# A change to a kernel

A Trainium2 kernel in raw Bass. Each change is traced through the code before it is run; then its result is given, and at the end why.

## The inputs

From the reference program:

~~~python
D_MODEL = 1024
BATCH = 1
SEQ = 256
DEPTH = 2
NORM_EPS = 1e-6
ROPE_THETA = 500000.0
A_HEADS = 4
A_HEAD_DIM = 64
A_WIDTH = A_HEADS * A_HEAD_DIM
A_DECAY_LORA = 64
A_ICLR_LORA = 64
A_GATE_LORA = 160
A_GN_EPS = 64e-5
A_SIZES = (A_WIDTH, A_WIDTH, A_WIDTH, A_DECAY_LORA, A_ICLR_LORA, A_GATE_LORA)
A_PROJ = sum(A_SIZES)
B_HEADS = 4
B_HEAD_DIM = 64
B_WIDTH = B_HEADS * B_HEAD_DIM
B_ROT_DIM = B_HEAD_DIM // 4
B_PATTERNS = ((128, 1), (512, 4), (2048, 16))
B_BLOCK = 128
B_PROJ = 3 * B_WIDTH
C_HEADS = 4
C_NOPE_DIM = 128
C_ROPE_DIM = 64
C_V_DIM = 128
C_Q_LORA = 256
C_KV_LORA = 128
C_WIDTH = C_HEADS * C_V_DIM
C_Q_BLOCK = 128
C_PROJ = C_Q_LORA + C_KV_LORA + C_ROPE_DIM
MIX_WIDTH = A_WIDTH + B_WIDTH + C_WIDTH
P_TOTAL = A_PROJ + B_PROJ + C_PROJ
D_FF = ((8 * D_MODEL + 767) // 768) * 256
GRID_W = 64
CTX_LEN = 256
N_MIXERS = 2
N_HEADS = 8
N_KV_HEADS = 2
HEAD_DIM = D_MODEL // N_HEADS
KV_REP = N_HEADS // N_KV_HEADS
Q_BLOCK = 128
WINDOW = 128
RMS_EPS = 1e-6
def setup_inputs(seed=0):
    out = dict(first_inputs(seed))
    for name, value in second_inputs(seed + 1).items():
        if name != "x":
            out[name + "_2"] = value
    return out
def setup_inputs(seed=0):
    import zlib
    import numpy as np
    out = dict(_drawn_inputs(seed))
    spreads = {}
    factors = {'a_decay_up': 4.263,
     'a_k_k': 5.293,
     'a_k_a': 4.251,
     'a_ln_w': 4.844,
     'a_ln_b': 4.436,
     'c_q_norm_g': 7.952,
     'c_kv_norm_g': 6.126,
     'norm1_gain_2': 8.0,
     'norm2_gain_2': 4.331,
     'q_norm_gain_2': 8.0,
     'k_norm_gain_2': 8.0,
     'attn_sinks_2': 8.0}
    for name, (base, spread) in spreads.items():
        noise = np.random.default_rng([zlib.crc32(name.encode()), seed]).standard_normal(out[name].shape)
        drawn = base * np.exp(spread * noise) if base else spread * noise
        out[name] = __import__('jax').numpy.asarray(drawn.astype(out[name].dtype))
    for name, factor in factors.items():
        out[name] = (out[name] * factor).astype(out[name].dtype)
    return out
~~~

## The kernel

This version passes the check below. Parts that the changes do not touch are left out, as marked.

~~~python
import math
from contextlib import ExitStack, contextmanager
import numpy as np
import concourse.bass as bass
from concourse import mybir
F32 = mybir.dt.float32
U32 = mybir.dt.uint32
I32 = mybir.dt.int32
ALU = mybir.AluOpType
ACT = mybir.ActivationFunctionType
AX = mybir.AxisListType.X
ds = bass.ds
P = 128
DEPTH = 2
SEQ = 256
TT = SEQ // P
# ... lines 17 to 34 left out
FF_TILES = D_FF // P
N_HEADS, N_KV, HEAD_DIM = 8, 2, 128
# ... lines 37 to 45 left out
WSLOTS = 3
# ... lines 47 to 112 left out
def chain(eng, own):
    counts = {}
    def link(ins, sem=own):
        counts[id(sem)] = counts.get(id(sem), 0) + 1
        ins.then_inc(sem, 1)
        eng.wait_ge(sem, counts[id(sem)])
    return link
# ... lines 120 to 122 left out
def stage(m, names, buffers=()):
    nc, own, names = m.nc, m.nc.next_id(), names.split()
    first = m.sem_first[m.stages % 2]
    assert len(names) <= STAGE_SEMS
    with ExitStack() as ctx:
        s = Names({n: nc.alloc_semaphore(f"{n}_{own}", num=first + i) for i, n in enumerate(names)})
        b = Names({n: ctx.enter_context(nc.sbuf_tensor(f"{n}_{own}", shape, dt)) for n, shape, dt in buffers})
        yield m.block, s, b
        m.stages += 1
        def join(eng):
            eng.drain().then_inc(m.joined, 1)
            eng.wait_ge(m.joined, JOINING * m.stages)
        @m.block.tensor
        def _(pe):
            join(pe)
        @m.block.scalar
        def _(act):
            join(act)
        @m.block.vector
        def _(v):
            join(v)
        @m.block.sync
        def _(sp):
            join(sp)
            sp.sem_clear(range(first, first + len(names)))
        for n in names:
            nc.release_semaphore(s[n])
# ... lines 150 to 165 left out
    def load_to(self, eng, g1, g0=0, done=None):
        for g in range(self.started, min(g1, len(self.sizes))):
            if done and self.previous[g] >= g0:
                eng.wait_ge(*done(self.previous[g] - g0))
            n, at = self.sizes[g], self.offsets[g]
            image = self.images[at:at + P * n].rearrange("(p n) -> p n", p=P)
            for c in range(0, n, PIECE):
                eng.dma_start(self.slot(g)[:, c:min(c + PIECE, n)], image[:, c:min(c + PIECE, n)]
                              ).then_inc(self.mem.w_landed[self.slot_of[g]], 16)
        self.started = max(self.started, min(g1, len(self.sizes)))
    def landed(self, eng, g):
        eng.wait_ge(self.mem.w_landed[self.slot_of[g]],
                    16 * sum(self.pieces(n) for n in range(g + 1) if self.slot_of[n] == self.slot_of[g]))
# ... lines 179 to 184 left out
MODS = NG_ADA // DEPTH
G_IN, G_MOD = 0, 5
G_UQ = G_MOD + MODS
G_UKV, G_OUT, G_FF, G_DOWN = G_UQ + 1, G_UQ + 2, G_UQ + 4, G_UQ + 4 + FF_TILES // 2
G_FIRST_END = G_DOWN + -(-FF_TILES // 4)
# ... lines 190 to 192 left out
FIRST_AT = sum(SECOND_SIZES[name] for _, name in PRELUDE)
# ... lines 194 to 218 left out
VEC1 = dict(attn_norm_g=0, ffn_norm_g=8, a_mu=16, a_w0=25, a_a0=27, a_k_k=29, a_k_a=31, a_r_k=33, a_ln_w=35,
            a_ln_b=37, c_q_norm_g=39, c_kv_norm_g=41)
# ... lines 221 to 258 left out
    for part in (hi, mid, 2 * math.pi - hi - mid):
        link(v.scalar_tensor_tensor(out=b.angle[:, :, 1, :], in0=b.turns[:, :, :], scalar=-part,
                                    in1=b.angle[:, :, 1, :], op0=ALU.mult, op1=ALU.add))
# ... lines 262 to 272 left out
        ins = pe.matmul(dest, m.ones, sq[:, k, :], start=(k == 0), stop=(k == KT - 1))
    ins.then_inc(summed, 1)
def root_of_mean(act, m, sums, root):
    return act.activation(root, sums, ACT.Sqrt, bias=m.const("eps"), scale=1.0 / D)
# ... lines 277 to 282 left out
        k, src, c0, c1, gain, shift = steps[i]
        v.wait_ge(s.scaled_by, i + 1)
        v.tensor_scalar(out[:, k, c0:c1], out[:, k, c0:c1], shift(k), None, ALU.add).then_inc(s.normed, 1)
    for i, (k, src, c0, c1, gain, shift) in enumerate(steps):
# ... lines 287 to 309 left out
        g0 = FIRST_AT + l * G_FIRST_END
        sources = [(m.xT, 0, SEQ)]
        @block.sync
        def _(sp):
            sp.dma_start(m.h_now[:, :], m.kept_h[l]).then_inc(s.h_in, 16)
            if routing:
                sp.dma_start(b.scores[:, :, :], m.kept_scores[:, 0, R0:2 * PEER_HEADS, :]).then_inc(s.scores_in, 16)
            sp.dma_start(m.lora[:, :, :], d.lora[l]).then_inc(s.loras, 16)
            ring.load_to(sp, g0 + G_MOD + WSLOTS - 1, g0 + G_IN, lambda n: (s.prod_done, last_tile[n]))
# ... lines 319 to 338 left out
        def _(act):
            for j in range(len(tiles)):
                act.wait_ge(s.prod_done, j + 1)
                act.activation(dest[j], m.ps[:, j % BANKS, 0:256], ACT.Copy).then_inc(s.evacuated, 1)
            if routing:
                route_exp(act, s, b.top, PAIR * EARLY, PEER_HEADS)
            act.wait_ge(s.loras, 16)
# ... lines 346 to 368 left out
def rwkv(nc, m, d, ring, l, rows):
    F2 = 2 * SEQ
    two = lambda n: (n, [P, 2, SEQ], F32)
# ... lines 372 to 377 left out
    sems = ("step_v step_a step_p acted lora_done ready_kk kk_sum kk_root ready_bonus bonus_sum bonus_used scaled turned tok_done "
            "pairs_done masked level_ready w_done w_copied upd_done inv_copied invT_copied rhs_done rhs_copied sa_done sa_copied "
            "grow_done state_ready y_done y_copied mean_done centered var_done var_root act_tanh mod_done mod_copied mod_kept0 mod_kept1")
    with stage(m, sems, bufs) as (block, s, b):
        b.update({n: m.ctx_more[:, i, :].rearrange("p (c t) -> p c t", c=8) for i, n in enumerate(("mt", "mkt", "inv", "invT"))})
        b.update(bv=b.sig, v0=b.kk, v1=b.k2, sa0=b.sig, sa1=b.ic, y=b.cum, p_prev=b.yc, th=b.yc, sg=b.r0, at=b.inv, ct=b.ms,
                 rhs=b.p_inv[:, 0, :], tmp=b.p_inv[:, 1, :].rearrange("p (f e) -> p f e", f=2))
        flat = lambda t: t[:, :, :].rearrange("p f t -> p (f t)")
        vec = lambda n, f: m.vcol(VEC1[n] + f)
        R, K, V = m.pf[:, 0:2, :], m.pf[:, 2:4, :], m.pf[:, 4:6, :]
        bank = lambda i: m.ps[:, i, :]
# ... lines 389 to 392 left out
        g0 = FIRST_AT + l * G_FIRST_END
# ... lines 394 to 397 left out
        def _(sp):
            for n in range(MODS):
                ring.load_to(sp, g0 + G_MOD + WSLOTS + n, g0 + G_MOD, lambda k: (s.mod_done, k + 1))
                sp.wait_ge(s.mod_copied, n + 1)
                for q in range(COLUMN_GROUPS):
                    sp.dma_start(m.kept_mod[2 * q:2 * q + 2, 512 * (l * MODS + n):512 * (l * MODS + n + 1)], mod_row(n)[GROUP * q:GROUP * q + 2, :]).then_inc(
                        mod_kept(n), 16)
            for n in range(2):
                sp.wait_ge(mod_kept(n), 16 * COLUMN_GROUPS * MODS // 2)
        @block.tensor
        def _(pe):
# ... lines 409 to 520 left out
            for i, (f, p, t) in enumerate(head_tiles):
# ... lines 522 to 525 left out
                for q in range(2):
                    c = 2 * t + q
                    ins = pe.matmul(o[:, q * CHUNK:(q + 1) * CHUNK], b.state[:, c, f, :],
                                    (b.r0, b.r1)[p][:, f, c * CHUNK:(c + 1) * CHUNK], start=False, stop=True,
                                    skip_group_check=True)
# ... lines 531 to 536 left out
        def _(act):
# ... lines 538 to 540 left out
            for f in range(2):
                act.wait_ge(s.lora_done, 1)
                act.activation(b.sig[:, f, :], m.ps[:, 0, f * SEQ:(f + 1) * SEQ], ACT.Sigmoid,
                               bias=vec("a_w0", f)).then_inc(s.acted, 1)
            for f in range(2):
                act.wait_ge(s.lora_done, 2)
                act.activation(b.ic[:, f, :], m.ps[:, 1, f * SEQ:(f + 1) * SEQ], ACT.Sigmoid,
                               bias=vec("a_a0", f)).then_inc(s.acted, 1)
# ... lines 549 to 583 left out
        def _(v):
# ... lines 585 to 611 left out
            v.sem_inc(s.scaled, 1)
# ... lines 613 to 615 left out
            v.sem_inc(s.scaled, 1)
# ... lines 617 to 619 left out
            v.sem_inc(s.scaled, 1)
# ... lines 621 to 651 left out
            v.sem_inc(s.state_ready, 1)
            for c in range(NCHUNK):
# ... lines 654 to 661 left out
                if c + 1 < NCHUNK:
# ... lines 663 to 668 left out
                    v.sem_inc(s.state_ready, 1)
# ... lines 670 to 680 left out
            rows.take(v, 3, "rwkv")
            v.wait_ge(s.var_root, 1)
            link(v.reciprocal(flat(b.sq), flat(b.sq)))
# ... lines 684 to 688 left out
            rows.take_rest(v, "rwkv")
ATT_SEMS = "scores_done maxed exped weighed turned probs_copied out_done out_copied step_v sunk"
AHEAD = 2
# ... lines 692 to 698 stand in the diff
    def tensor(pe):
        def scores(i):
            u = units[i]
            if i >= SB:
                pe.wait_ge(s.exped, i - SB + 1)
            for n, (q, k) in enumerate(u.pieces):
                ins = pe.matmul(score(i), q, k, start=(n == 0), stop=(u.hide is None and n == len(u.pieces) - 1),
                                skip_group_check=True)
            if u.hide is not None:
                ins = pe.matmul(score(i)[:, 0:SEQ], m.ident, u.hide, start=False, stop=True, skip_group_check=True)
# ... lines 709 to 716 left out
        def out(i):
            u = units[i]
# ... lines 719 to 721 left out
            for k, val in enumerate(u.vals):
                ins = pe.matmul(m.ps[:, SB + 2 + i % 2, 0:P], val, b.pt[:, i % 2, k * P:(k + 1) * P],
                                start=(k == 0), stop=(k == len(u.vals) - 1))
# ... lines 725 to 736 stand in the diff
            u = units[i]
            act.wait_ge(s.maxed, i + 1)
            if i >= SB:
                act.wait_ge(s.turned, i - SB + 1)
            if u.sink is not None:
                act.activation(red(i, 3), red(i, 1), ACT.Exp, bias=u.sink[0]).then_inc(s.sunk, 1)
            act.activation(b.ex[:, i % SB, 0:u.n_keys], score(i), ACT.Exp, bias=red(i, 1), scale=u.scale,
                           accum_out=red(i, 2)).then_inc(s.exped, 1)
        def probs(i):
            u = units[i]
# ... lines 747 to 749 left out
            act.activation(b.pt[:, i % 2, 0:u.n_keys], m.ps[:, SB + i % 2, 0:u.n_keys], ACT.Copy).then_inc(s.probs_copied, 1)
        def out(i):
            u = units[i]
            act.wait_ge(s.out_done, i + 1)
            act.activation(u.dest, m.ps[u.rows, SB + 2 + i % 2, 0:P], ACT.Copy).then_inc(s.out_copied, 1)
        exps(0)
# ... lines 756 to 767 stand in the diff
            link(v.tensor_reduce(red(i, 0), score(i), AX, ALU.max))
            if u.sink is None:
                link(v.tensor_scalar(red(i, 1), red(i, 0), -u.scale, None, ALU.mult), s.maxed)
            else:
                link(v.tensor_scalar(red(i, 1), red(i, 0), -u.scale, u.sink[1], ALU.mult, ALU.min), s.maxed)
        def weigh(i):
            u = units[i]
# ... lines 775 to 780 left out
                link(v.tensor_tensor(total, total, red(i, 3), ALU.add))
            link(v.reciprocal(total, total))
# ... lines 783 to 902 stand in the diff
            for t in range(TT):
                units.append(unit([(b2.qb[:, f, t * P:(t + 1) * P], (b2.kb0, b2.kb1)[p][:, f, :])], SEQ, B_SCALE,
# ... lines 905 to 907 left out
        for h in range(C_HEADS):
            for t in range(TT):
                q = slice(t * P, (t + 1) * P)
# ... lines 911 to 926 stand in the diff
        @block.sync
        def _(sp):
            ring.load_to(sp, group + NG_O + WSLOTS, group, lambda n: (s.prod_done, 4 * (n + 1)))
        @block.tensor
        def _(pe):
            def square_sum(k):
                pe.wait_ge(s.squared, k + 1)
                return pe.matmul(m.ps[:, 0, 0:SEQ], m.ones, b.sq[:, k, :], start=(k == 0), stop=(k == KT - 1))
            for j in range(KT):
# ... lines 936 to 942 left out
                ins.then_inc(s.prod_done, 1)
# ... lines 944 to 948 left out
        def _(act):
            for k in range(KT):
                act.wait_ge(s.added, k + 1)
                square(act, dst, b.sq, k, s.squared)
            act.wait_ge(s.summed, 1)
            root_of_mean(act, m, m.ps[:, 0, 0:SEQ], m.root).then_inc(s.root, 1)
        @block.vector
        def _(v):
            for j in range(KT):
                v.wait_ge(s.prod_done, j + 1)
                ps = m.ps[:, j, 0:SEQ]
                if gate is None:
                    v.tensor_tensor(dst[:, j, :], dst[:, j, :], ps, ALU.add).then_inc(s.added, 1)
                else:
                    v.scalar_tensor_tensor(out=dst[:, j, :], in0=ps, scalar=gate(j), in1=dst[:, j, :],
                                           op0=ALU.mult, op1=ALU.add).then_inc(s.added, 1)
                if rows:
                    rows.take(v, 2, "out_projection")
            if rows:
                rows.take_rest(v, "out_projection")
# ... lines 969 to 974 left out
def feed_forward(nc, m, d, ring, l, rows):
    routing = l == 0
    with stage(m, NORM_SEMS + " squared summed root end_squared_act end_squared_dve mean_done end_rooted gu_done sig_done gated acted down_done added step_v tables_in tanh_in tanh_out scores_in " + ROUTE_SEMS,
# ... lines 978 to 981 left out
        g0 = FIRST_AT + l * G_FIRST_END
# ... lines 983 to 987 left out
        def _(sp):
            if last:
                latent_tables(sp, m, d, s.tables_in)
            if routing:
                sp.dma_start(b.scores[:, :, :], m.kept_scores[:, 1, :, :]).then_inc(s.scores_in, 16)
            ring.load_to(sp, g0 + G_FIRST_END + WSLOTS, g0 + G_FF,
                         lambda n: (s.gu_done, 2 * (n + 1)) if n < FF_TILES // 2 else (s.down_done, n - FF_TILES // 2 + 1))
            if last:
                sp.wait_ge(s.tables_in, 16 * LATENT_TABLES)
        @block.tensor
        def _(pe):
            for j in range(FF_TILES):
# ... lines 1000 to 1004 left out
                for part in range(2):
                    w = view(KT, 256, part * KT * 256)(ring.slot(g))
                    for k in range(KT):
                        if j + part == 0:
                            pe.wait_ge(s.normed, k + 1)
# ... lines 1010 to 1012 left out
            for gi in range(ND):
# ... lines 1014 to 1016 left out
                for kk in range(min(4, FF_TILES - 4 * gi)):
                    j = 4 * gi + kk
                    pe.wait_ge(s.acted, j + 1)
                    for o in range(KT):
                        ins = pe.matmul(m.ps[:, 2 + o // 2, (o % 2) * SEQ:(o % 2 + 1) * SEQ], w[:, kk, o * P:(o + 1) * P],
                                        b.act[:, j, :], start=(j == 0 and o % 2 == 0), stop=(j == FF_TILES - 1),
                                        skip_group_check=True)
# ... lines 1024 to 1034 left out
        def _(act):
# ... lines 1036 to 1045 left out
            for k in range(KT):
                act.wait_ge(s.added, k // 2 + 1)
                square(act, m.xT, sq, k, s.squared)
                if last and k < KT // 2:
                    act.activation(end_sq[:, k, :], m.xT[:, k, :], ACT.Square, scale=final_gain(m, k)).then_inc(s.end_squared_act, 1)
            act.wait_ge(s.summed, 1)
            if last:
                act.wait_ge(s.mean_done, 1)
                act.activation(m.in_root, end_mean, ACT.Sqrt).then_inc(s.end_rooted, 1)
# ... lines 1055 to 1058 left out
        def _(v):
# ... lines 1060 to 1093 left out
            if last:
# ... lines 1095 to 1098 left out
                v.wait_ge(s.summed, 1)
                link(v.tensor_scalar(end_mean, sums, NORM_EPS / D, NORM_EPS * NORM_EPS, ALU.mult, ALU.add))
# ... lines 1101 to 1110 stand in the diff
        kept = [SLOTS - tail for tail in CTX_TAILS]
        self.order = [(blk, v, k) for blk in range(TT) for v, n in ((0, SLOTS), (1, kept[blk])) for k in range(n)]
# ... lines 1113 to 1115 left out
        for l, share in enumerate((self.FIRST_SHARE, self.SECOND_SHARE, self.TAIL_SHARE)):
# ... lines 1117 to 1123 left out
    def wide(l, name):
        if l == DEPTH:
            return -1
        return 2 * l if name == "in_projection" else 2 * l + 1 if name == "rwkv" else 2 * l + 2
# ... lines 1128 to 1130 left out
        self.slots, self.after, self.opened, self.turn = [], [], [], []
# ... lines 1132 to 1151 left out
    def landed(self, r):
        return self.m.ctx_row_in[self.slots[r]], 16 * self.turn[r]
    def fetch(self, pool):
        m, first_stage = self.m, self.m.stages
        for r, (blk, v, k) in enumerate(self.order):
            if v == 0 and k % PAIR_SLOTS == 0:
                pool.wait_ge(m.routed, routed_count(0, blk, k // PAIR_SLOTS))
            if self.opened[r] >= 0:
                pool.wait_ge(m.joined, JOINING * (first_stage + PHASE_STAGES[self.opened[r]]))
# ... lines 1161 to 1165 left out
            ).then_inc(self.landed(r)[0], 16)
    def begin(self, l):
        self.l = l
    def take(self, v, n, name):
        m = self.m
        for r in range(self.taken, min(self.taken + n, self.ends[self.l, name])):
            blk, second, k = self.order[r]
            row = self.slot(r)
            v.wait_ge(*self.landed(r))
            if second:
                v.wait_ge(m.ctx_used, r)
                v.scalar_tensor_tensor(out=m.tail_sum[blk], in0=row, scalar=m.ctx_weight[:, blk, k:k + 1],
                                       in1=m.tail_sum[blk], op0=ALU.mult, op1=ALU.add).then_inc(m.ctx_used, 1)
            else:
                v.scalar_tensor_tensor(out=row, in0=row, scalar=1.0, in1=m.h_now[:, :], op0=ALU.mult, op1=ALU.mult,
                                       accum_out=m.ctx_dots[:, k:k + 1]).then_inc(m.ctx_used, 1)
            self.taken = r + 1
    def take_rest(self, v, name):
        self.take(v, self.ends[self.l, name] - self.taken, name)
# ... lines 1185 to 1196 left out
    link(v.scalar_tensor_tensor(out=out, in0=dots, scalar=0.5, in1=weight, op0=ALU.mult, op1=ALU.mult))
    v.wait_ge(s.tanh_out, turn)
    link(v.scalar_tensor_tensor(out=out, in0=th, scalar=1.0, in1=out, op0=ALU.add, op1=ALU.mult))
def gelu_tanh(act, s, th, turn):
    act.wait_ge(s.tanh_in, turn)
    act.activation(th, th, ACT.Tanh, scale=math.sqrt(2 / math.pi)).then_inc(s.tanh_out, 1)
def first_layer(nc, m, d, ring, l, rows):
    rows.begin(l)
    in_projection(nc, m, d, ring, l, rows)
    rwkv(nc, m, d, ring, l, rows)
    with ExitStack() as ctx:
        sb = lambda n, shape: ctx.enter_context(nc.sbuf_tensor(f"{n}_{l}", [P] + shape, F32))
# ... lines 1209 to 1216 stand in the diff
    m.lora = sb("lora", [4, 256])
    m.mix = sb("mix", [KT, SEQ])
# ... lines 1219 to 1222 left out
    m.rawq, m.rawk, m.vtok_b, m.cq = (low[:, at + 2 * SEQ * n:at + 2 * SEQ * (n + 1)].rearrange("p (j t) -> p j t", t=SEQ)
                                      for n in range(4))
    at += 8 * SEQ
    m.ckv, m.kr = low[:, at:at + SEQ], low[:, at + SEQ:at + 2 * SEQ]
# ... lines 1227 to 1231 left out
    def _(pool):
        rows.fetch(pool)
# ... lines 1234 to 1241 left out
        def _(sp):
            sp.dma_start(d.out, m.xT[:, :, :]).then_inc(s.written, 16)
            sp.wait_ge(s.written, 16)
def build(nc, d):
    with ExitStack() as ctx:
# ... lines 1247 to 1257 left out
        m.const = lambda n: m.c[:, CONST_AT[n][0]:CONST_AT[n][0] + CONST_AT[n][1]]
        m.masks = lambda n, t: m.const(n)[:, t * SEQ:(t + 1) * SEQ]
        m.ident, m.ones, m.blk64, m.perm_b, m.perm_c = (m.const(n) for n in "ident ones blk64 perm_b perm_c".split())
        m.ps = ctx.enter_context(nc.psum_tensor("ps", [P, 8, 512], F32))
        m.w = sb("w_ring", [WSLOTS, WSLOT])
        m.w_landed = [ctx.enter_context(nc.semaphore(f"w_landed{i}")) for i in range(WSLOTS)]
        m.xT = sb("xT", [KT, SEQ])
        m.vectors = sb("vectors", [VEC2_AT + DEPTH * VEC2_ROWS])
        m.vcol = lambda i: m.vec[:, i:i + 1]
# ... lines 1267 to 1269 left out
        m.rope = sb("rope", [2, 2, SEQ])
# ... lines 1271 to 1289 left out
        ring = WeightRing(m, d.weights, d.sizes, {FIRST_AT + l * G_FIRST_END + g for l in range(DEPTH) for g in range(G_MOD, G_OUT)})
        m.block = ctx.enter_context(nc.Block())
        use_layer(m, 0)
        context_first(nc, m, d, ring)
        rows = ContextRows(m, d)
# ... lines 1295 to 1321 left out
        def _(sp):
            ring.load_to(sp, g0 + NG_ADA + WSLOTS, g0, lambda n: (s.prod_done, n + 1))
# ... lines 1324 to 1389 left out
def modulation_gains(v, link, m, products):
    bias = m.vec2[:, VEC2["ada_b_2"]:VEC2["ada_b_2"] + 6 * KT]
# ... lines 1392 to 1394 left out
        link(v.scalar_tensor_tensor(out=m.gain[:, n, :, :], in0=m.mod[:, sc:sc + KT, :], scalar=1.0, in1=g,
                                    op0=ALU.add, op1=ALU.mult))
LATENTS, CONTEXT = 0, 1
# ... lines 1398 to 1401 left out
def project_qkv(nc, m, ring, g0, parts, q_cols, rstd, roots, rows=None, closing=False, late_consts=None):
    N = SEQ * len(parts)
    T = N_HEADS + N_KV
    roped = parts[0][1] == LATENTS
    with stage(m, NORM_SEMS + " prod_done sq_done sum_done root2 head_normed rope_done roped v_done v_copied step_v closed consts_in",
# ... lines 1407 to 1413 left out
        def _(sp):
            ring.load_to(sp, g0 + NG_QKV + WSLOTS, g0, lambda n: (s.prod_done, 4 * (n + 1)) if n < 2 else (s.v_done, N // P))
            if late_consts is not None:
                sp.dma_start(m.c[:, LATE_AT:CONSTS.shape[1]], late_consts[:, LATE_AT:CONSTS.shape[1]]).then_inc(s.consts_in, 16)
                sp.wait_ge(s.consts_in, 16)
        @block.tensor
        def _(pe):
# ... lines 1421 to 1438 left out
            def partner(j):
                pe.wait_ge(s.head_normed, j + 1)
                if j >= 1:
                    pe.wait_ge(s.roped, j)
                pe.matmul(m.ps[:, 6, 0:SEQ], m.perm_c, dest(j)[:, 0:SEQ], start=True, stop=True).then_inc(s.rope_done, 1)
# ... lines 1444 to 1461 left out
        def _(act):
            def root(j):
                act.wait_ge(s.sum_done, j + 1)
                if j >= 2:
                    act.wait_ge(s.head_normed, j - 1)
                act.activation(b.hrs[:, j % 2, 0:width(j)], m.ps[:, 4 + j % 2, 0:width(j)], ACT.Sqrt, bias=m.const("eps"),
                               scale=1.0 / HEAD_DIM).then_inc(s.root2, 1)
            for j in range(T + 1):
                if j < T:
                    act.wait_ge(s.prod_done, j + 1)
                    if j >= 2:
                        act.wait_ge(s.sum_done, j - 1)
                    act.activation(b.hsq[:, j % 2, 0:width(j)], m.ps[:, j % 4, 0:width(j)], ACT.Square).then_inc(s.sq_done, 1)
                if j:
                    root(j - 1)
            for t in range(N // P):
                act.wait_ge(s.v_done, t // 2 * 2 + 2)
                act.activation(m.vtok[:, t, :], value_bank(t), ACT.Copy).then_inc(s.v_copied, 1)
        @block.vector
        def _(v):
# ... lines 1482 to 1498 left out
            def rope(j):
                v.wait_ge(s.rope_done, j + 1)
                q = dest(j)[:, 0:SEQ]
                link(v.tensor_tensor(b.t1[:, :], q, m.latent[:, 0, :], ALU.mult))
                link(v.tensor_tensor(b.t2[:, :], m.ps[:, 6, 0:SEQ], m.latent[:, 1, :], ALU.mult))
                link(v.tensor_tensor(q, b.t1[:, :], b.t2[:, :], ALU.add), s.roped)
# ... lines 1505 to 1513 left out
def second_attention(nc, m, kind, keep=None, rows=None):
    with stage(m, ATT_SEMS + " kept", attention_buffers(SEQ + CTX)) as (block, s, b):
        n = CTX if kind == "context" else SEQ + CTX
        units = []
        for h in range(N_HEADS):
            g = h // (N_HEADS // N_KV)
            for t in range(TT):
                q = slice(t * P, (t + 1) * P)
                window = kind == "window"
                units.append(unit([(m.qT[:, h, q], m.kT[:, g, 0:n])], n, X_SCALE,
# ... lines 1524 to 1530 stand in the diff
                sp.dma_start(keep[0], m.kT[:, :, :]).then_inc(s.kept, 16)
                sp.dma_start(keep[1], m.vtok[:, :, :]).then_inc(s.kept, 16)
                sp.wait_ge(s.kept, 32)
        @block.tensor
        def _(pe):
            tensor(pe)
        @block.scalar
        def _(act):
# ... lines 1539 to 1545 stand in the diff
PAIR = 2
PAIRS = PEER_HEADS // PAIR
# ... lines 1548 to 1555 left out
class Route:
# ... lines 1557 to 1560 left out
    def pace(self, ins, lag=0):
# ... lines 1562 to 1597 left out
    def experts(self, q, n):
        v, m, b = self.v, self.m, self.b
        H, S = slice(PAIR * q, PAIR * (q + 1)), slice(PAIR_SLOTS * q, PAIR_SLOTS * (q + 1))
# ... lines 1601 to 1609 left out
        elif n < 3:
            half = n - 1
# ... lines 1612 to 1618 left out
        else:
# ... lines 1620 to 1623 left out
            v.sem_inc(m.routed, 1)
# ... lines 1625 to 1632 left out
    def weights(self, h0, h1, turn=0):
# ... lines 1634 to 1639 left out
def route_exp(act, s, top, h0, h1, turn=0):
# ... lines 1641 to 1644 left out
def peer_queries(nc, m, d, ring, g0, i, source, z, early, top=None, keep_h=None, prefetch=0, rows=None, entries=None):
# ... lines 1646 to 1656 left out
        def _(sp):
            sp.dma_start(b.subT[:, :, :], d.keys_by_feature[i]).then_inc(s.keys_in, 16)
            if context:
                sp.dma_start(m.kept_c, source[:, :, :]).then_inc(s.kept, 16)
            ring.load_to(sp, g0 + NG_PQ + prefetch, g0, lambda n: (s.prod_done, 4 * (n + 1)))
            if context:
                sp.wait_ge(s.scores_copied, PEER_HEADS)
                sp.dma_start(m.kept_scores[:, 0, LAST:T, :], m.scores[:, 0, LAST:T, :]).then_inc(s.kept, 16)
                sp.dma_start(m.kept_scores[:, 1, LAST:T, :], m.scores[:, 1, LAST:T, :]).then_inc(s.kept, 16)
                sp.wait_ge(s.kept, 16 * 5)
# ... lines 1667 to 1734 left out
        def _(v):
            norm_dve(v, chain(v, s.step_v), s, m.hT, sources, [modulated(m, 1, SH2, z)], m.root, m.root)
            if rows:
                rows.take_rest(v, "peer_queries")
            route = Route(v, m, s, b, i, 0, [0], lambda r: m.scores[:, 0, r, :], m.expert, m.weight, top)
            for q in range(early):
                for n in range(Route.STEPS):
                    v.wait_ge(s.scores_copied, Route.heads_needed(q, n))
                    route.step(q, n)
            route.shift(0, PAIR * early)
            route.weights(0, PAIR * early)
            if entries:
                v.wait_ge(s.h_copied, 2)
                for e in range(EARLY_DOTS):
                    entry_dot(v, m, entries, e, s.dotted)
# ... lines 1750 to 1756 left out
class Entries:
# ... lines 1758 to 1789 left out
    def landed(self, e):
        return self.m.entry_in[self.place(e)], 16 * (self.landed_before[self.place(e)] + e // self.count + 1)
# ... lines 1792 to 1796 left out
def peer_experts(nc, m, d, ring, i, blocks, prefetch, entries, top):
# ... lines 1798 to 1805 left out
    with stage(m, "used dotted step_v tanh_in halved tanh_out weighted built acc_done turned added "
# ... lines 1807 to 1810 left out
        between = i + 1 < DEPTH
# ... lines 1812 to 1820 left out
        def _(sp):
            if between:
                sp.dma_start(products, m.kept_mod.rearrange("z (k p) -> k z p", p=P)).then_inc(s.products_in, 16)
                sp.dma_start(m.cT[:, :, :], m.kept_c).then_inc(s.stream_in, 16)
            sp.wait_ge(s.used, TOTAL)
            ring.load_to(sp, prefetch)
# ... lines 1827 to 2012 left out
        project_qkv(nc, m, ring, g, [(m.cT, CONTEXT)], CTX, m.root, m.root, late_consts=d.consts)
# ... lines 2014 to 2017 left out
        peer_queries(nc, m, d, ring, g, 0, m.cT, CONTEXT, EARLY, keep_h=m.kept_h, prefetch=WSLOTS)
# ... lines 2019 to 2073 left out
~~~

## The check

Each version is built for the chip and then run in the instruction-level simulator with its race detector on. The run must end, and the outputs must be finite and agree with the reference within bounds. A version can fail by a data race, a semaphore race, a deadlock, NaN or inf, wrong values, a read of memory that it has not written, or a refusal by the build. The simulator fills memory that was never written with NaN and refuses most reads of bytes that still belong to an earlier tile.

## Change 1, to the kernel above

~~~diff
--- before.py
+++ after.py
@@ -692,7 +692,7 @@
 SB = AHEAD + 1
 def attention_buffers(keys):
     return [("ex", [P, SB, keys], F32), ("pt", [P, 2, keys], F32), ("red", [P, SB, 4], F32)]
-def attention(m, s, b, units, between=None):
+def attention(m, s, b, units, between=None, pe_between=None, act_between=None):
     N = len(units)
     score = lambda i: m.ps[:, i % SB, 0:units[i].n_keys]
     red = lambda i, c: b.red[:, i % SB, c:c + 1]
@@ -725,12 +725,16 @@
             ins.then_inc(s.out_done, 1)
         for i in range(AHEAD):
             scores(i)
+        if pe_between:
+            pe_between(pe, -1)
         for i in range(N):
             if i + AHEAD < N:
                 scores(i + AHEAD)
             if i:
                 out(i - 1)
             turn(i)
+            if pe_between:
+                pe_between(pe, i)
         out(N - 1)
     def scalar(act):
         def exps(i):
@@ -756,12 +760,13 @@
         for i in range(N):
             if i + 1 < N:
                 exps(i + 1)
+            if act_between:
+                act_between(act, i)
             if i >= 1:
                 out(i - 1)
             probs(i)
         out(N - 1)
-    def vector(v):
-        link = chain(v, s.step_v)
+    def vector(v, link):
         def top(i):
             u = units[i]
             v.wait_ge(s.scores_done, i + 1)
@@ -783,120 +788,35 @@
             link(v.tensor_scalar(ex, ex, total, None, ALU.mult), s.weighed)
         for i in range(AHEAD):
             top(i)
+        if between:
+            between(v, -1)
         for i in range(N):
             weigh(i)
             if i + AHEAD < N:
                 top(i + AHEAD)
             if between:
-                between(v)
+                between(v, i)
     return tensor, scalar, vector
 def unit(pieces, keys, scale, values, dest, rows=slice(0, P), hide=None, count=None, sink=None):
     return Names(pieces=pieces, n_keys=keys, scale=scale, vals=values, dest=dest, rows=rows, hide=hide, seen=count,
                  sink=sink)
-def latent_heads(nc, m, d, ring, l, b2, rows):
-    sems = ("step_v sq_done sum_done root_done normed prod_done copied rope_in rope_done roped used")
-    with stage(m, sems, [("csq", [P, 3, SEQ], F32), ("crs", [P, 2, SEQ], F32), ("t1", [P, 2, SEQ], F32),
-                          ("t2", [P, 2, SEQ], F32)]) as (block, s, b):
+HEAD_SEMS = " sq_done sum_done root_done normed prod_done copied rope_done roped"
+CQR, CQN0, CKN0, CQN1, CKN1, CV0, CV1 = range(7)
+LATE_HEADS = {2: CQN1, 3: CKN1, 4: CV0, 5: CV1}
+def first_attention(nc, m, d, ring, l, b2, rows):
+    with stage(m, ATT_SEMS + HEAD_SEMS, attention_buffers(SEQ)
+               + [("csq", [P, 3, SEQ], F32), ("crs", [P, 2, SEQ], F32), ("t1", [P, 2, SEQ], F32), ("t2", [P, 2, SEQ], F32)]
+               ) as (block, s, b):
         flat = lambda t: t.rearrange("p f t -> p (f t)")
         cosb, sinb, cosc, sinc = (m.rope[:, i, j, :] for i in range(2) for j in range(2))
         two = lambda a: a.unsqueeze(1).broadcast_to([P, 2, SEQ])
+        wide = lambda i: m.ps[:, i, :].rearrange("p (f t) -> p f t", f=2)
         g0 = FIRST_AT + l * G_FIRST_END
         uq = lambda k: ring.slot(g0 + G_UQ)[:, k * 768:(k + 1) * 768]
         ukv = ring.slot(g0 + G_UKV)[:, 0:1024]
-        @block.sync
-        def _(sp):
-            ring.load_to(sp, g0 + G_OUT + WSLOTS, g0 + G_UQ, lambda n: (s.prod_done, (3, 7)[n]))
-        @block.tensor
-        def _(pe):
-            pe.matmul(m.ps[:, 0, :], m.perm_b, flat(m.rawq[:, :, :]), start=True, stop=True).then_inc(s.rope_done, 1)
-            pe.matmul(m.ps[:, 1, :], m.perm_b, flat(m.rawk[:, :, :]), start=True, stop=True).then_inc(s.rope_done, 1)
-            pe.matmul(m.ps[:, 2, 0:SEQ], m.perm_c, m.kr[:, :], start=True, stop=True).then_inc(s.rope_done, 1)
-            pe.wait_ge(s.sq_done, 2)
-            pe.matmul(m.ps[:, 3, 0:SEQ], m.ones, b.csq[:, 0, :], start=True, stop=False, skip_group_check=True)
-            pe.matmul(m.ps[:, 3, 0:SEQ], m.ones, b.csq[:, 1, :], start=False, stop=True,
-                      skip_group_check=True).then_inc(s.sum_done, 1)
-            pe.matmul(m.ps[:, 4, 0:SEQ], m.ones, b.csq[:, 2, :], start=True, stop=True).then_inc(s.sum_done, 1)
-            pe.wait_ge(s.normed, 3)
-            ring.landed(pe, g0 + G_UQ)
-            for h in range(4):
-                for k in range(2):
-                    ins = pe.matmul(m.ps[:, 5 + h // 2, (h % 2) * SEQ:(h % 2 + 1) * SEQ], uq(k)[:, h * P:(h + 1) * P],
-                                    m.cq[:, k, :], start=(k == 0), stop=(k == 1))
-                if h % 2:
-                    ins.then_inc(s.prod_done, 1)
-            for j in range(2):
-                for k in range(2):
-                    ins = pe.matmul(m.ps[:, 7, j * SEQ:(j + 1) * SEQ], uq(k)[:, 512 + j * P:512 + (j + 1) * P],
-                                    m.cq[:, k, :], start=(k == 0), stop=(k == 1))
-            ins.then_inc(s.prod_done, 1)
-            ring.landed(pe, g0 + G_UKV)
-            pe.wait_ge(s.normed, 3)
-            pe.wait_ge(s.copied, 2)
-            for h in range(4):
-                ins = pe.matmul(m.ps[:, 3 + h // 2, (h % 2) * SEQ:(h % 2 + 1) * SEQ], ukv[:, h * 256:h * 256 + P],
-                                m.ckv[:, :], start=True, stop=True)
-                if h % 2:
-                    ins.then_inc(s.prod_done, 1)
-            for t in range(TT):
-                pe.matmul(m.ps[:, 5 + t, :], m.ckv[:, t * P:(t + 1) * P],
-                          ukv.rearrange("p (h e) -> p h e", h=4)[:, :, P:256], start=True, stop=True).then_inc(s.prod_done, 1)
-            pe.wait_ge(s.copied, 3)
-            pe.wait_ge(s.roped, 1)
-            pe.matmul(m.ps[:, 0, :], m.perm_c, flat(b2.cqr[:, :, :]), start=True, stop=True).then_inc(s.rope_done, 1)
-        @block.scalar
-        def _(act):
-            act.activation(flat(b.csq[:, 0:2, :]), flat(m.cq[:, :, :]), ACT.Square).then_inc(s.sq_done, 1)
-            act.activation(b.csq[:, 2, :], m.ckv[:, :], ACT.Square).then_inc(s.sq_done, 1)
-            for i, n in enumerate((256, 128)):
-                act.wait_ge(s.sum_done, i + 1)
-                act.activation(b.crs[:, i, :], m.ps[:, 3 + i, 0:SEQ], ACT.Sqrt, bias=m.const("eps"),
-                               scale=1.0 / n).then_inc(s.root_done, 1)
-            for j in range(2):
-                act.wait_ge(s.prod_done, j + 1)
-                act.activation(flat(b2.cqn[:, 2 * j:2 * j + 2, :]), m.ps[:, 5 + j, :], ACT.Copy).then_inc(s.copied, 1)
-            act.wait_ge(s.prod_done, 3)
-            act.activation(flat(b2.cqr[:, :, :]), m.ps[:, 7, :], ACT.Copy).then_inc(s.copied, 1)
-            for j in range(2):
-                act.wait_ge(s.prod_done, 4 + j)
-                act.activation(flat(b2.ckn[:, 2 * j:2 * j + 2, :]), m.ps[:, 3 + j, :], ACT.Copy).then_inc(s.copied, 1)
-            for t in range(TT):
-                act.wait_ge(s.prod_done, 6 + t)
-                act.activation(b2.cv[:, t, :], m.ps[:, 5 + t, :], ACT.Copy).then_inc(s.copied, 1)
-        @block.vector
-        def _(v):
-            link = chain(v, s.step_v)
-            def rope(src, partner, cos, sin, outs):
-                link(v.tensor_tensor(b.t1[:, :, :], src, two(cos), ALU.mult))
-                link(v.tensor_tensor(b.t2[:, :, :], partner, two(sin), ALU.mult))
-                if len(outs) == 1:
-                    link(v.tensor_tensor(outs[0], b.t1[:, :, :], b.t2[:, :, :], ALU.add))
-                else:
-                    link(v.tensor_tensor(b.t1[:, :, :], b.t1[:, :, :], b.t2[:, :, :], ALU.add))
-                    for i, o in enumerate(outs):
-                        link(v.tensor_scalar(o, b.t1[:, :, :], m.const(f"half{i}"), None, ALU.mult))
-            for i, (dst, col) in enumerate(((m.cq, "c_q_norm_g"), (None, "c_kv_norm_g"))):
-                v.wait_ge(s.root_done, i + 1)
-                link(v.reciprocal(b.crs[:, i, :], b.crs[:, i, :]))
-                for f in range(2 - i):
-                    t = m.cq[:, f, :] if i == 0 else m.ckv[:, :]
-                    link(v.scalar_tensor_tensor(out=t, in0=t, scalar=m.vcol(VEC1[col] + f), in1=b.crs[:, i, :],
-                                                op0=ALU.mult, op1=ALU.mult), s.normed)
-            wide = lambda i: m.ps[:, i, :].rearrange("p (f t) -> p f t", f=2)
-            rows.take(v, 3, "latent_heads")
-            v.wait_ge(s.rope_done, 3)
-            rope(m.rawq[:, :, :], wide(0), cosb, sinb, [b2.qb[:, :, :]])
-            rope(m.rawk[:, :, :], wide(1), cosb, sinb, [b2.kb0[:, :, :], b2.kb1[:, :, :]])
-            link(v.tensor_tensor(b.t1[:, 0, :], m.kr[:, :], cosc, ALU.mult))
-            link(v.tensor_tensor(b.t2[:, 0, :], m.ps[:, 2, 0:SEQ], sinc, ALU.mult))
-            link(v.tensor_tensor(b.t1[:, 0, :], b.t1[:, 0, :], b.t2[:, 0, :], ALU.add))
-            for i in range(2):
-                link(v.tensor_scalar(b2.kr2[:, i, :], b.t1[:, 0, :], m.const(f"half{i}"), None, ALU.mult))
-            v.sem_inc(s.roped, 1)
-            rows.take_rest(v, "latent_heads")
-            v.wait_ge(s.rope_done, 4)
-            rope(b2.cqr[:, :, :], wide(0), cosc, sinc, [b2.cqr[:, :, :]])
-def first_attention(nc, m, d, b2, rows):
-    with stage(m, ATT_SEMS, attention_buffers(SEQ)) as (block, s, b):
+        head_bank = {CQR: 4, CQN0: 5, CKN0: 6, CQN1: 7, CKN1: 7, CV0: 7, CV1: 7}
+        head_dest = {CQR: flat(b2.cqr[:, :, :]), CQN0: flat(b2.cqn[:, 0:2, :]), CQN1: flat(b2.cqn[:, 2:4, :]),
+                     CKN0: flat(b2.ckn[:, 0:2, :]), CKN1: flat(b2.ckn[:, 2:4, :]), CV0: b2.cv[:, 0, :], CV1: b2.cv[:, 1, :]}
         units = []
         for h in range(B_HEADS):
             f, p = h // 2, h % 2
@@ -911,16 +831,125 @@
                 units.append(unit([(b2.cqn[:, h, q], b2.ckn[:, h, :]), (b2.cqr[:, h // 2, q], b2.kr2[:, h % 2, :])],
                                   SEQ, C_SCALE, [b2.cv[:, k, h * P:(h + 1) * P] for k in range(TT)],
                                   m.mix[:, 4 + h, q], hide=m.masks("causal_hide", t)))
-        tensor, scalar, vector = attention(m, s, b, units, lambda v: rows.take(v, 1, "attention"))
+        def up_queries(pe, part, c0):
+            for j in range(2):
+                for k in range(2):
+                    ins = pe.matmul(m.ps[:, head_bank[part], j * SEQ:(j + 1) * SEQ], uq(k)[:, c0 + j * P:c0 + (j + 1) * P],
+                                    m.cq[:, k, :], start=(k == 0), stop=(k == 1))
+            ins.then_inc(s.prod_done, 1)
+        def up_keys(pe, part, h0):
+            for j in range(2):
+                ins = pe.matmul(m.ps[:, head_bank[part], j * SEQ:(j + 1) * SEQ], ukv[:, (h0 + j) * 256:(h0 + j) * 256 + P],
+                                m.ckv[:, :], start=True, stop=True)
+            ins.then_inc(s.prod_done, 1)
+        def up_values(pe, part, t):
+            pe.matmul(m.ps[:, head_bank[part], :], m.ckv[:, t * P:(t + 1) * P],
+                      ukv.rearrange("p (h e) -> p h e", h=4)[:, :, P:256], start=True, stop=True).then_inc(s.prod_done, 1)
+        def heads_on_tensor(pe, i):
+            if i < 0:
+                pe.wait_ge(s.normed, 2)
+                ring.landed(pe, g0 + G_UQ)
+                up_queries(pe, CQR, 512)
+                up_queries(pe, CQN0, 0)
+                pe.wait_ge(s.normed, 3)
+                ring.landed(pe, g0 + G_UKV)
+                up_keys(pe, CKN0, 0)
+            elif i == 0:
+                pe.wait_ge(s.copied, CQR + 1)
+                pe.wait_ge(s.roped, 2)
+                pe.matmul(m.ps[:, 7, :], m.perm_c, flat(b2.cqr[:, :, :]), start=True, stop=True).then_inc(s.rope_done, 1)
+            elif i == 2:
+                pe.wait_ge(s.roped, 3)
+                up_queries(pe, CQN1, 2 * P)
+            elif i == 3:
+                pe.wait_ge(s.copied, CQN1 + 1)
+                up_keys(pe, CKN1, 2)
+            elif i == 4:
+                pe.wait_ge(s.copied, CKN1 + 1)
+                up_values(pe, CV0, 0)
+            elif i == 5:
+                pe.wait_ge(s.copied, CV0 + 1)
+                up_values(pe, CV1, 1)
+            elif i == 6:
+                pe.wait_ge(s.copied, CV1 + 1)
+        def head_copy(act, part):
+            act.wait_ge(s.prod_done, part + 1)
+            act.activation(head_dest[part], m.ps[:, head_bank[part], :], ACT.Copy).then_inc(s.copied, 1)
+        def heads_on_scalar(act, i):
+            if i == 0:
+                for part in (CQR, CQN0, CKN0):
+                    head_copy(act, part)
+            elif i - 1 in LATE_HEADS:
+                head_copy(act, LATE_HEADS[i - 1])
+        links = {}
+        def heads_on_vector(v, i):
+            link = links["link"]
+            if i < 0:
+                norm(v, link, 1)
+                link(v.tensor_tensor(b.t1[:, 0, :], m.kr[:, :], cosc, ALU.mult))
+                link(v.tensor_tensor(b.t2[:, 0, :], m.ps[:, 7, 0:SEQ], sinc, ALU.mult))
+                link(v.tensor_tensor(b.t1[:, 0, :], b.t1[:, 0, :], b.t2[:, 0, :], ALU.add))
+                for j in range(2):
+                    link(v.tensor_scalar(b2.kr2[:, j, :], b.t1[:, 0, :], m.const(f"half{j}"), None, ALU.mult))
+                v.sem_inc(s.roped, 1)
+            elif i == 1:
+                v.wait_ge(s.rope_done, 4)
+                rope(v, link, b2.cqr[:, :, :], wide(7), cosc, sinc, [b2.cqr[:, :, :]])
+                v.sem_inc(s.roped, 1)
+            if i >= 0:
+                rows.take(v, 1 + i % 2, "attention")
+        def rope(v, link, src, partner, cos, sin, outs):
+            link(v.tensor_tensor(b.t1[:, :, :], src, two(cos), ALU.mult))
+            link(v.tensor_tensor(b.t2[:, :, :], partner, two(sin), ALU.mult))
+            if len(outs) == 1:
+                link(v.tensor_tensor(outs[0], b.t1[:, :, :], b.t2[:, :, :], ALU.add))
+            else:
+                link(v.tensor_tensor(b.t1[:, :, :], b.t1[:, :, :], b.t2[:, :, :], ALU.add))
+                for j, o in enumerate(outs):
+                    link(v.tensor_scalar(o, b.t1[:, :, :], m.const(f"half{j}"), None, ALU.mult))
+        def norm(v, link, n):
+            v.wait_ge(s.root_done, n + 1)
+            link(v.reciprocal(b.crs[:, n, :], b.crs[:, n, :]))
+            for f in range(2 - n):
+                t = m.ckv[:, :] if n else m.cq[:, f, :]
+                link(v.scalar_tensor_tensor(out=t, in0=t, scalar=m.vcol(VEC1["c_kv_norm_g" if n else "c_q_norm_g"] + f),
+                                            in1=b.crs[:, n, :], op0=ALU.mult, op1=ALU.mult), s.normed)
+        tensor, scalar, vector = attention(m, s, b, units, heads_on_vector, heads_on_tensor, heads_on_scalar)
+        @block.sync
+        def _(sp):
+            ring.load_to(sp, g0 + G_OUT + WSLOTS, g0 + G_UQ, lambda n: (s.prod_done, (CQN1 + 1, CV1 + 1)[n]))
         @block.tensor
         def _(pe):
+            pe.matmul(m.ps[:, 0, :], m.perm_b, flat(m.rawq[:, :, :]), start=True, stop=True).then_inc(s.rope_done, 1)
+            pe.matmul(m.ps[:, 1, :], m.perm_b, flat(m.rawk[:, :, :]), start=True, stop=True).then_inc(s.rope_done, 1)
+            pe.matmul(m.ps[:, 7, 0:SEQ], m.perm_c, m.kr[:, :], start=True, stop=True).then_inc(s.rope_done, 1)
+            pe.wait_ge(s.sq_done, 2)
+            for k in range(2):
+                ins = pe.matmul(m.ps[:, 3, 0:SEQ], m.ones, b.csq[:, k, :], start=(k == 0), stop=(k == 1))
+            ins.then_inc(s.sum_done, 1)
+            pe.matmul(m.ps[:, 4, 0:SEQ], m.ones, b.csq[:, 2, :], start=True, stop=True).then_inc(s.sum_done, 1)
+            pe.wait_ge(s.roped, 1)
             tensor(pe)
         @block.scalar
         def _(act):
+            act.activation(flat(b.csq[:, 0:2, :]), flat(m.cq[:, :, :]), ACT.Square).then_inc(s.sq_done, 1)
+            act.activation(b.csq[:, 2, :], m.ckv[:, :], ACT.Square).then_inc(s.sq_done, 1)
+            for i, n in enumerate((256, 128)):
+                act.wait_ge(s.sum_done, i + 1)
+                act.activation(b.crs[:, i, :], m.ps[:, 3 + i, 0:SEQ], ACT.Sqrt, bias=m.const("eps"),
+                               scale=1.0 / n).then_inc(s.root_done, 1)
             scalar(act)
         @block.vector
         def _(v):
-            vector(v)
+            link = links["link"] = chain(v, s.step_v)
+            v.wait_ge(s.rope_done, 1)
+            rope(v, link, m.rawq[:, :, :], wide(0), cosb, sinb, [b2.qb[:, :, :]])
+            v.wait_ge(s.rope_done, 2)
+            rope(v, link, m.rawk[:, :, :], wide(1), cosb, sinb, [b2.kb0[:, :, :], b2.kb1[:, :, :]])
+            v.sem_inc(s.roped, 1)
+            norm(v, link, 0)
+            v.wait_ge(s.rope_done, 3)
+            vector(v, link)
             rows.take_rest(v, "attention")
 def out_projection(nc, m, ring, group, src, dst, gate, rows=None):
     with stage(m, "prod_done added squared summed root", [("sq", [P, KT, SEQ], F32)]) as (block, s, b):
@@ -1101,10 +1130,10 @@
                 v.wait_ge(s.summed, 2)
                 v.scalar_tensor_tensor(out=end_mean, in0=end_sums, scalar=1.0 / D, in1=end_mean, op0=ALU.mult,
                                        op1=ALU.add).then_inc(s.mean_done, 1)
-PHASE_STAGES = (0, 1, 2, 7, 8)
+PHASE_STAGES = (0, 1, 2, 6, 7)
 class ContextRows:
-    FIRST_SHARE = dict(in_projection=30, rwkv=44, latent_heads=8, attention=19, out_projection=15, feed_forward=110)
-    SECOND_SHARE = dict(in_projection=36, rwkv=44, latent_heads=8, attention=20, out_projection=16, feed_forward=114)
+    FIRST_SHARE = dict(in_projection=30, rwkv=48, attention=22, out_projection=16, feed_forward=110)
+    SECOND_SHARE = dict(in_projection=36, rwkv=50, attention=21, out_projection=17, feed_forward=114)
     TAIL_SHARE = dict(project_qkv=8, attention=16, out_projection=14, peer_queries=10)
     def __init__(self, m, d):
         self.m, self.d = m, d
@@ -1209,8 +1238,7 @@
         b2 = Names(qb=sb("qb", [2, SEQ]), kb0=sb("kb0", [2, SEQ]), kb1=sb("kb1", [2, SEQ]),
                              cqn=sb("cqn", [4, SEQ]), cqr=sb("cqr", [2, SEQ]), ckn=sb("ckn", [4, SEQ]),
                              kr2=sb("kr2", [2, SEQ]), cv=sb("cv", [TT, 512]))
-        latent_heads(nc, m, d, ring, l, b2, rows)
-        first_attention(nc, m, d, b2, rows)
+        first_attention(nc, m, d, ring, l, b2, rows)
     out_projection(nc, m, ring, FIRST_AT + l * G_FIRST_END + G_OUT, m.mix, m.xT, None, rows)
     feed_forward(nc, m, d, ring, l, rows)
 def first_block(nc, m, d, ring, sb, rows):
@@ -1524,7 +1552,7 @@
                                   [m.vtok[:, k, g * P:(g + 1) * P] for k in range(n // P)], m.hT[:, h, q],
                                   hide=m.latent[:, 2 + t, :] if window else None,
                                   sink=(m.sink[:, 0, h:h + 1], m.sink[:, 1, h:h + 1]) if window else None))
-        tensor, scalar, vector = attention(m, s, b, units, (lambda v: rows.take(v, 1, "attention")) if rows else None)
+        tensor, scalar, vector = attention(m, s, b, units, (lambda v, i: rows.take(v, i >= 0, "attention")) if rows else None)
         @block.sync
         def _(sp):
             if keep:
@@ -1539,7 +1567,7 @@
             scalar(act)
         @block.vector
         def _(v):
-            vector(v)
+            vector(v, chain(v, s.step_v))
             if rows:
                 rows.take_rest(v, "attention")
 ROUTE_SEMS = "step_r shifted exped"
~~~

### Trace

1. The diff, hunk by hunk.
   - `attention` gains `pe_between` and `act_between`, called with an index; `between` gets one too; `vector` takes `link`.
   - `latent_heads` goes; its work moves into `first_attention`, over PSUM banks 0-7, with `HEAD_SEMS` and the buffers `csq`, `crs`, `t1`, `t2`.
   - `head_bank` places CQR in 4, CQN0 in 5, CKN0 in 6, and the four late parts and both `perm_c` partners in 7.
   - The `sync` block's ring waits become `prod_done` 4 and 7.
   - `PHASE_STAGES` and the two share tables are renumbered.
   - `second_attention` adapts its lambda and passes its own chain.

2. Bank map. `SB` is 3, so scores use banks 0, 1, 2. `probs` reads `m.ps[:, SB + i % 2]`, banks 3 and 4. `out` uses banks 5 and 6. Bank 7 is free of attention. Head work therefore meets attention in banks 0, 1, 3, 4, 5 and 6.

3. Banks 0 and 1: `perm_b` products are read by VectorE's two `rope` calls. Both are linked, then `v.sem_inc(s.roped, 1)` follows. TensorE has `pe.wait_ge(s.roped, 1)` before `tensor(pe)`, so `scores(0)` and `scores(1)` come after those reads. The same wait covers `qb`, `kb0` and `kb1`.

4. Bank 3 holds the `cq` square sum, read by the first Sqrt ACTIVATE (`root_done` 1). `norm(v, link, 0)` waits `root_done` 1 and raises `normed` to 2, and TensorE waits `normed` 2 before anything of `turn(0)`. Bank 3 is ordered.

5. Bank 4 holds the `ckv` square sum, read by the second Sqrt: `act.activation(b.crs[:, i, :], m.ps[:, 3 + i, 0:SEQ], ...)` with i = 1, raising `root_done` to 2. The next writer is `up_queries(pe, CQR, 512)`, since `head_bank[CQR]` is 4. What does TensorE wait for before it? The list is `sq_done` 2, `roped` 1, `normed` 2 and `ring.landed(pe, g0 + G_UQ)`.
   - `sq_done` 2 concerns the squares, which precede both roots.
   - `roped` 1 comes from VectorE after `rope_done` 2; no ScalarE root is behind it.
   - `normed` 2 comes from `norm(0)`, whose wait is `v.wait_ge(s.root_done, 0 + 1)`. That is the first root only.
   - `landed` waits on a weight DMA, not on ScalarE.
   - `scores(0)` and `scores(1)` wait on `exped` only from i = 3 on.

   `norm(1)`, which waits `root_done` 2, is called from `heads_on_vector(v, -1)`, and its increment is `normed` 3. TensorE waits for that only after issuing CQR and CQN0. So a read of bank 4 by ScalarE and a write of bank 4 by TensorE have no edge between them.

6. Could the removed code have carried that edge? The old TensorE stream had `pe.wait_ge(s.normed, 3)` before any query product, and its products went to banks 5, 6 and 7. Both the wait and the separate banks are gone for CQR. The write covers `j * SEQ:(j + 1) * SEQ` for j = 0, 1, all 512 columns on 128 partitions, so it overlaps columns 0:256 of the read. The Trainium skill's PSUM page says a TensorE write and a ScalarE access to one bank and quadrant at once raise `PSUM_COLLISION`, with no arbitration, and that semaphores must guard by bank.

7. How near are the two in time? ScalarE runs the second root straight after the first, while VectorE still does a reciprocal and two `scalar_tensor_tensor` ops after `root_done` 1. The read probably finishes first in practice, so values would likely be right. A race detector looks for an ordering, and none is printed. The one leniency is a detector that credits VectorE's wait with a second increment that happened to have arrived.

8. Remaining banks. Bank 4 again: `turn(1)` follows `copied` 1 at i = 0, fine. Banks 5 and 6: ScalarE copies CQR, CQN0 and CKN0 before `probs(0)`. The head of `out` on TensorE is left out, so its wait on `probs_copied` is not seen. Bank 7: the `kr` partner is read before `roped` 2, the `cqr` partner before `roped` 3, and each later part waits for the previous copy (`copied` 4, 5, 6).

9. Deadlock trips.
   - Start: VectorE goes norm 0, `top(0)`, `top(1)`, norm 1. TensorE has issued both scores before it waits for `normed` 3. ScalarE runs `exps(0)`, `exps(1)`, then copies on `prod_done` 1 to 3, all issued by then.
   - i = 1: VectorE waits `rope_done` 4, issued at TensorE's i = 0 after `copied` 1 and `roped` 2.
   - i = 3: TensorE waits `copied` 4; ScalarE at i = 3 does `exps(4)`, then copies CQN1 on `prod_done` 4, issued at i = 2.
   - i = 6: `copied` 7 is given by CV1 on ScalarE's i = 6, with `prod_done` 7 from TensorE's i = 5.
   - `scores(8)`, the first C unit, runs at i = 6 with `copied` 6 and `roped` 3 already seen, covering CQN0, CKN0, `cqr` and `kr2`. `out(8)` at i = 9 follows `copied` 7 for `cv`. Heads 2 and 3 start at `scores(12)`, i = 10.

   No cycle appears.

10. In-place `cqr`: `perm_c` reads it before `rope_done` 4, and VectorE overwrites it only after that wait. `csq` reads of `cq` and `ckv` precede the norms through `sum_done` and `root_done`. Ring: UQ's last reader is CQN1 at `prod_done` 4, UKV's is CV1 at 7, matching `(CQN1 + 1, CV1 + 1)[n]`.

11. Counts. Shares: 30+48+22+16+110 = 226 and 30+44+8+19+15+110 = 226; the second sums are both 238. One stage fewer in layer 0 turns phases 7 and 8 into 6 and 7. Semaphores: 10 + 9 = 19, under `rwkv`'s 41 in the same `STAGE_SEMS`. Stage buffers are 14,384 bytes a partition against 9,216; the total cannot be formed.

12. In `second_attention`, `rows.take(v, i >= 0, ...)` takes none at -1, then one per unit, as before. The chain is created once per stage, and `normed` counts 1, 2, 3 through `link`, which is consistent.

13. Weighing: one gap stands, the unguarded reuse of bank 4 by CQR against ScalarE's second root read. It exists on every schedule as a missing order and comes early in the stage. The rest closes or rests on unseen lines. The forecast is a data race, with some chance that the detector's accounting lets it through.

Verdict before the run: it fails with a data race (chance of passing: 21 in 100).

### Result

The version failed with a data race.

~~~text
PsumBankConflict: PSUM bank conflict (core 0): PE WRITE(ps) and the earlier Activation READ(ps) both use PSUM bank 4, partitions 0-31, and nothing orders them: the earlier instruction is Activation instruction #212 and engine PE is only synchronized with Activation instructions through #211.
Prior Instruction I-5756 : ACT Activation wait:S[sum_done_5515]>=2 out=[dt.float32@crs_5515_set+256:[[512, 128], [1, 256]]] in=[dt.float32@ps_set+2048:[[4096, 128], [1, 256]], dt.float32@consts_sb_set+644:[[3734, 128], [1, 1]], 0.0078125, 0] func=ActivationFunctionType.Sqrt  update:S[root_done_5515]++1
Current Instruction I-5548 :  PE Matmult wait:S[w_landed0]>=800 out=[dt.float32@ps_set+2048:[[4096, 128], [1, 256]]] in=[dt.float32@low_set+3840:[[4864, 128], [1, 256]], dt.float32@w_ring_set+512:[[13056, 128], [1, 128]]] start_tensor_calc=True stop_tensor_calc=False tile_size=(128, 128) tile_position=(0, 0) 
~~~

## Trying a fix

Step 5 found this. Activation #212, the Sqrt waiting `sum_done` 2, reads bank 4 (`ps_set+2048`); I-5548, CQR's first `up_queries` matmul, writes it. PE is synchronized only through #211. A wait for `root_done` 2 orders it and keeps `head_bank`.

~~~diff
--- before.py
+++ after.py
@@ -849,4 +849,5 @@
             if i < 0:
                 pe.wait_ge(s.normed, 2)
+                pe.wait_ge(s.root_done, 2)
                 ring.landed(pe, g0 + G_UQ)
                 up_queries(pe, CQR, 512)
~~~

The second Sqrt raises `root_done` to 2 on completion, so its read of bank 4 precedes CQR's write. No cycle arises: that Sqrt needs only `sum_done` 2, issued by TensorE before `tensor(pe)`. No count or buffer changes. The remaining risk is a second fault hidden by this one: likely `out(0)` on bank 5 relies on an unseen `probs_copied` wait. The other printed bank reuses are ordered. Chance of passing: 87 in 100.

The patched version passed the check.

The pass confirms that the missing order was the fault and that the new wait closes no cycle in the simulator; the patched version was not run on a chip. The patch cures: it waits on the reader's own completion. It gives up only CQR starting before the second Sqrt ends. Raising the first wait to `normed` 3 would also order them, since VectorE raises it only after waiting for `root_done` 2. The forecast's remark on `out(0)` was a guess at left-out lines. Its sentence that the other printed bank reuses are ordered goes too far: `out(1)` writes bank 6, which CKN0's copy reads, and the printed waits of TensorE do not order that either, so it rests on the same left-out lines.

## Why change 1 failed

The Trainium skill's PSUM page decides it: accesses by two engines to one bank and quadrant need a semaphore, since the hardware neither stalls nor arbitrates. Before the change, `normed` 3 and banks 5 to 7 protected the query products. A chip is exposed too: an overlap raises `PSUM_COLLISION` and can spoil the read, and an early write would replace the sum.

The trace in hindsight. The trace forecast the data race rightly; step 5 decided it by listing TensorE's waits before the CQR write, and step 6 found the lost wait. Step 11 miscounts twice: "10 + 9 = 19" should be 10 + 8 = 18, since `HEAD_SEMS` holds eight names, and "`rwkv`'s 41" should be 39. Its conclusion about the limit stands. Step 9's "all issued by then" is not assured: CKN0 waits for `normed` 3, which VectorE raises only after `top(1)`, the step that also lets `exps(1)` start. No cycle follows, since `norm(v, link, 1)` waits only for the second Sqrt, which ScalarE runs before `scalar(act)`. Step 7's "probably finishes first" was a timing guess, and the leniency it allowed the detector was not given. Step 8 left the wait at the head of `out` open, on lines left out; the patched version's pass shows no fault there in the simulator.

To carry over. When two stages are merged and a product moves to a PSUM bank and quadrant that another engine still reads, find a wait by the writer that implies that very read's completion. A counter reached after only the first of two reads does not cover the second.
